# A change to a kernel

A Trainium2 kernel in raw Bass. Each change is traced through the code before it is run; then its result is given, and at the end why.

## The inputs

From the reference program:

~~~python
D_MODEL = 2048
BATCH = 1
SEQ = 256
DEPTH = 2
N_MEM = 256
MEM_HEADS = 4
MEM_HEAD_DIM = 128
MEM_WIDTH = MEM_HEADS * MEM_HEAD_DIM
MIX_WIDTH = D_MODEL
TOKEN_WIDTH = MIX_WIDTH - MEM_WIDTH
POOL_GROUPS = 4
POOL_WINDOWS = (2, 4, 8, 16)
POOL_GROUP_DIM = TOKEN_WIDTH // POOL_GROUPS
MLA_HEADS = 12
QK_NOPE_DIM = 128
QK_ROPE_DIM = 64
V_HEAD_DIM = 128
Q_LORA_RANK = 512
KV_LORA_RANK = 512
ROPE_THETA = 10000.0
Q_BLOCK = 128
MLA_SCALE = (QK_NOPE_DIM + QK_ROPE_DIM) ** -0.5
MLA_IN_WIDTH = Q_LORA_RANK + KV_LORA_RANK + QK_ROPE_DIM + MEM_WIDTH
MLA_OUT_WIDTH = MLA_HEADS * V_HEAD_DIM + MEM_WIDTH
D_FF = 5632
CONV_WIDTH = 3
N_POOL_LAYERS = (DEPTH + 1) // 2
N_MLA_LAYERS = DEPTH // 2
ALPHA = (2 * DEPTH) ** 0.25
BETA = (8 * DEPTH) ** -0.25
LN_EPS = 1e-5
RMS_EPS = 1e-6
kernel_name = "hybrid_pool_mla_memory_encoder"
~~~

The reference program's inputs, by name, type and shape:

~~~text
x: float32 [1, 256, 2048]
mem: float32 [1, 256, 2048]
positions: int32 [1, 256]
pool_w_in: float32 [1, 2048, 2048]
pool_group_w: float32 [1, 4, 384, 384]
pool_scale: float32 [1, 1536]
pool_w_out: float32 [1, 2048, 2048]
mla_w_in: float32 [1, 2048, 1600]
mla_q_norm_g: float32 [1, 512]
mla_kv_norm_g: float32 [1, 512]
mla_w_uq: float32 [1, 512, 2304]
mla_w_uk: float32 [1, 512, 1536]
mla_w_uv: float32 [1, 512, 1536]
mla_w_out: float32 [1, 2048, 2048]
mem_w_kv: float32 [2, 2048, 1024]
ln1_g: float32 [2, 2048]
ln1_b: float32 [2, 2048]
ln2_g: float32 [2, 2048]
ln2_b: float32 [2, 2048]
ffn_w_up: float32 [2, 2048, 11264]
ffn_conv_w: float32 [2, 3, 11264]
ffn_conv_b: float32 [2, 11264]
ffn_w_down: float32 [2, 5632, 2048]
~~~

## The kernel

This version passes the check below. Parts that the changes do not touch are left out, as marked.

~~~python
from contextlib import ExitStack
import concourse.bass as bass
from concourse import mybir
P = 128
F32 = mybir.dt.float32
F32R = mybir.dt.float32r
I32 = mybir.dt.int32
ALU = mybir.AluOpType
ACT = mybir.ActivationFunctionType
AX_X = mybir.AxisListType.X
RING = 4
UNIT = 1024
BANK = 512
HEAD = 128
ROPE = 64
WINDOWS = (2, 4, 8, 16)
PAD = 8
MAGIC = 1.5 * 2.0 ** 23
TWO_PI_PARTS = (6.28125, 1.9350051879882812e-03, 3.0199159819e-07)
class Steps:
    def __init__(self, engine, sem):
        self.engine, self.sem, self.n, self.turn = engine, sem, 0, 0
    def done(self, instruction):
        instruction.then_inc(self.sem, 1)
        self.n += 1
        return self.n
    def wait(self, n=None):
        self.engine.wait_ge(self.sem, (self.n if n is None else n) + self.turn)
    def loop(self, i, per_turn):
        self.first, self.per_turn = self.n, per_turn
        self.turn = i * per_turn
    def end_loop(self, turns):
        assert self.n - self.first == self.per_turn, (self.n - self.first, self.per_turn)
        self.turn = 0
        self.n = self.first + self.per_turn * turns
def encoder_trunk(nc, x, mem, positions, pool_w_in, pool_group_w, pool_scale, pool_w_out, mla_w_in,
                  mla_q_norm_g, mla_kv_norm_g, mla_w_uq, mla_w_uk, mla_w_uv, mla_w_out, mem_w_kv,
                  ln1_g, ln1_b, ln2_g, ln2_b, ffn_w_up, ffn_conv_w, ffn_conv_b, ffn_w_down, inv_freq, out):
    _, S, D = x.shape
    DEPTH = ffn_w_up.shape[0]
    FF = ffn_w_down.shape[1]
    KC = D // P
    FC = FF // P
    TB = S // P
    MEM_HEADS = mem_w_kv.shape[2] // (2 * HEAD)
    MLA_HEADS = mla_w_uk.shape[2] // HEAD
    QL = mla_w_uq.shape[1]
    LC = QL // P
    POOL_CH = D - MEM_HEADS * HEAD
    POOL_CHUNKS = POOL_CH // P
    GC = POOL_CHUNKS // len(WINDOWS)
    ALPHA = (2 * DEPTH) ** 0.25
    MEM_SCALE = HEAD ** -0.5
    MLA_SCALE = (HEAD + ROPE) ** -0.5
    assert (S, D, DEPTH, FC, MEM_HEADS, MLA_HEADS, LC) == (256, 2048, 2, 44, 4, 12, 4)
    UG = KC // 2
    DG = FC // 2
    FG = FC // 4
    U_IN0 = 2 * UG
    U_K = [0, U_IN0 + 4 * UG]
    U_GW = U_K[1] + UG
    U_OUT = [U_GW + 6, 0]
    U_V = [UG, U_OUT[0] + 4 * UG]
    U_UP = [U_V[1] + UG, 0]
    U_DOWN = [U_UP[0] + 2 * FG * UG, 0]
    U_IN1 = U_DOWN[0] + 4 * DG
    U_UQ = U_IN1 + 3 * UG + 2
    U_QR = U_UQ + 6
    U_UK = U_QR + 3
    U_UV = U_UK + 6
    U_OUT[1] = U_UV + 6
    U_UP[1] = U_OUT[1] + 4 * UG
    U_DOWN[1] = U_UP[1] + 2 * FG * UG
    U_END = U_DOWN[1] + 4 * DG
    G_IN0, G_GW, G_OUT0 = 2, 7, 10
    G_K, G_V = [0, 6], [1, G_OUT0 + 4]
# ... lines 77 to 79 left out
    G_UQ = G_IN1 + 4
    G_QR = G_UQ + 3
    G_UK = G_QR + 2
    G_UV = G_UK + 3
    G_OUT1 = G_UV + 3
    G_OUT = [G_OUT0, G_OUT1]
    G_UP = [G_UP0, G_OUT1 + 4]
    G_DOWN = [G_DOWN0, G_OUT1 + 4 + 2 * FG]
    H_K, H_IN0 = [0, 5], 1
    H_GW = H_K[1] + 1
    H_OUT = [H_GW + 3, 0]
    H_UP = [H_OUT[0] + 3, 0]
    H_DOWN = [H_UP[0] + 2 * FG, 0]
    H_IN1 = H_DOWN[0] + 3
    H_UQ = H_IN1 + 4
    H_QR = H_UQ + 3
    H_UK = H_QR + 2
# ... lines 97 to 99 left out
    kv_scratch = nc.dram_tensor("kv_scratch", (P, 8 * S), F32, kind="Internal").ap()
    with ExitStack() as ctx:
        def sb(name, shape, dt=F32):
            return ctx.enter_context(nc.sbuf_tensor(name, shape, dt))
        def sem(name):
            return ctx.enter_context(nc.semaphore(name))
# ... lines 106 to 109 left out
        KB = 1024
# ... lines 111 to 114 left out
        XY = base0
        AR = XY + KC * 2 * S * 4
        TR = AR + FC * 2 * S * 4
        assert nc.sbuf_base == TR + 3088 * 4, (nc.sbuf_base, TR)
        def at(name, shape, offset, dt=F32):
            return nc.alloc_sbuf_tensor_at(name, shape, dt, offset=offset)
# ... lines 121 to 176 left out
        ps = ctx.enter_context(nc.psum_tensor("ps", [P, 8, BANK], F32))
# ... lines 178 to 253 left out
        def bank_set(g):
            return (g % 2) * 4
        def first_cols(g, nb=4):
            return ps[:, bank_set(g):bank_set(g) + nb, 0:S]
        def second_cols(g, nb=4):
            return ps[:, bank_set(g):bank_set(g) + nb, S:2 * S]
        def stat_banks(k):
            b = bank_set(LN_AT[k][4]) + 2
            return b, b + 1
        def head_bank(l, kind, n):
            banks = ((4, 5, 6, 7, 0, 1, 2, 3), (2, 3, 0, 1, 4, 5, 6, 7))[l]
            return banks[{"scores": n % 3, "turned": 3 + n % 3, "out": 6 + n % 2}[kind]]
        def wide(t, n):
            return t.to_broadcast([P, n, S])
        LN_AT = [(0, 0, U_OUT[0], UG, G_OUT[0], H_OUT[0]), (0, 1, U_DOWN[0], DG, G_DOWN[0], H_DOWN[0]),
                 (1, 0, U_OUT[1], UG, G_OUT[1], H_OUT[1]), (1, 1, U_DOWN[1], DG, G_DOWN[1], H_DOWN[1])]
        OUT_TURN = POOL_CHUNKS // 2
        SINGLES = 4
        PIECES = [(c, 1) for c in range(SINGLES)] + [(c, 2) for c in range(SINGLES, KC, 2)]
        NP = len(PIECES)
        EARLY = 2
        U_NEXT = [U_V[1], U_IN1, U_UP[1], U_END]
        def pieces_in(j):
            return sum(c <= 2 * j + 1 for c, _ in PIECES)
        def splits_after(k, p):
            if k == 0:
                return min(U_NEXT[0] + RING + 2 + p, U_UP[0] + RING + 2)
            first_left = RING if p > 1 else RING - 1
            return U_NEXT[k] + max(first_left, min(PIECES[p][0] // 2, RING + 2 if k != 1 else KC))
        HEADS = [[("mem", h) for h in range(MEM_HEADS)],
                 [("mem", h) for h in range(MEM_HEADS)] + [("mla", h) for h in range(MLA_HEADS)]]
        HEAD0 = [0, MEM_HEADS]
        FIRST_STEPS, LAST_STEPS = range(2), [range(2, len(heads) + 3) for heads in HEADS]
        def y_chunk(l, n):
            kind, h = HEADS[l][n]
            return POOL_CHUNKS + h if kind == "mem" else h
        def n_loads(u):
            if U_QR <= u < U_QR + 3:
                return LC
            return 2 if U_GW <= u < U_GW + 6 or U_IN1 + 2 * UG <= u < U_IN1 + 2 * UG + 2 or U_UQ <= u < U_QR else 1
        def landed(u):
            return 16 * sum(n_loads(v) for v in range(u % RING, u + 1, RING))
        @block.sync
        def _(sp):
            def load(u, src, turn=0):
                s = u % RING
                if u >= RING:
                    sp.wait_ge(lo_ready, u - RING + 1 + turn)
                sp.dma_start(raw[:, s, :].rearrange("p (a b) -> p a b", a=2), src).then_inc(raw_landed[s], 16)
            def load_parts(u, parts):
                s = u % RING
                assert len(parts) == n_loads(u)
                sp.wait_ge(lo_ready, u - RING + 1)
                for cols, n, src in parts:
                    if cols is None:
                        dst = raw[:, s, :].rearrange("p (c w) -> p c w", c=8)[:, :, n * ROPE:(n + 1) * ROPE]
                    else:
                        dst = raw[:, s, cols].rearrange("p (a b) -> p a b", a=n)
                    sp.dma_start(dst, src).then_inc(raw_landed[s], 16)
            def rows(w):
                return w.rearrange("(c p) n -> p c n", p=P)
            def load_groups(u0, w, cols, n_units, first=0):
                for g, c in enumerate(cols):
                    for j in range(n_units):
                        r = 2 * ((j + first) % n_units)
                        load(u0 + g * n_units + j, rows(w)[:, r:r + 2, c:c + 512])
            def load_group_loop(u0, w, n_groups, n_units):
                with sp.Fori(0, n_groups // 2) as i:
                    for g in range(2):
                        for j in range(n_units):
                            load(u0 + g * n_units + j,
                                 rows(w)[:, 2 * j:2 * j + 2,
                                         bass.ds(i * 1024 + g * 512, 512)],
                                 i * (2 * n_units))
            for q in range(4):
                sp.dma_start(mem_rows[:, :, q * 512:(q + 1) * 512],
# ... lines 330 to 350 left out
            load_groups(U_IN0, pool_w_in[0], (POOL_CH, 0, 512, 1024), UG)
            load_groups(U_K[1], mem_w_kv[1], (0,), UG)
            for r in range(6):
                blocks = [divmod(2 * r + h, GC) for h in range(2)]
# ... lines 355 to 359 left out
            def load_ffn(l):
                with sp.Fori(0, FG) as i:
                    for h in range(2):
                        for j in range(UG):
                            load(U_UP[l] + h * UG + j,
                                 rows(ffn_w_up[l])[:, 2 * j:2 * j + 2, bass.ds(i * 512 + h * FF, 512)], i * (2 * UG))
                load_group_loop(U_DOWN[l], ffn_w_down[l], 4, DG)
# ... lines 367 to 385 left out
            load_groups(U_UK, mla_w_uk[0], (0, 512, 1024), 2)
            load_groups(U_UV, mla_w_uv[0], (0, 512, 1024), 2)
            load_groups(U_OUT[1], mla_w_out[0], (0, 512, 1024, 1536), UG, OUT_TURN)
            load_ffn(1)
# ... lines 390 to 394 left out
        def walk(eng, split):
            state = [0]
            def to(n):
                n = min(n, U_END)
                while state[0] < n:
                    u = state[0]
                    turns = (n - u) // RING
                    calm = all(landed(v + RING * (turns - 1)) - landed(v) == 16 * (turns - 1) for v in range(u, u + RING)) \
                        if turns > 1 else False
                    if turns > 1 and calm and u >= RING:
                        with eng.Fori(0, turns) as i:
                            for j in range(RING):
                                split(u + j, i * RING, i * 16)
                        state[0] += RING * turns
                    else:
                        split(u, 0, 0)
                        state[0] += 1
            def skip(n):
                state[0] = n
            return to, skip
        @block.scalar
        def _(act):
            step = Steps(act, act_step)
            def split(u, turn, turn16):
                s = u % RING
                act.wait_ge(raw_landed[s], landed(u) + turn16)
                if u >= RING:
                    act.wait_ge(units_done, u - RING + 1 + turn)
                act.activation(w_hi[:, s, :], raw[:, s, :], ACT.Copy).then_inc(hi_ready, 1)
            split_to, skip_to = walk(act, split)
            def half_out(e, g, dst, nb=4):
                split_to(e + RING)
                act.wait_ge(units_done, e)
                act.activation(dst, first_cols(g, nb), ACT.Copy).then_inc(halves, 1)
            for j in range(KC // 2):
                act.wait_ge(mem_turned, j + 1)
                act.activation(mem_hl[:, 2 * j:2 * j + 2, 0:S], ps[:, j, :].rearrange("p (a b) -> p a b", a=2),
                               ACT.Copy).then_inc(mem_hi, 1)
            split_to(RING)
            act.wait_ge(trig, 1)
            act.activation(sin_t[:, 0, :], angle[:], ACT.Sin).then_inc(trig_done, 1)
            act.wait_ge(trig, 2)
            act.activation(cos_t[:, 0, :], turns[:], ACT.Sin).then_inc(trig_done, 1)
            def memory_keys(l):
                half_out(U_K[l] + UG, G_K[l], kv_mem[l][:, 0, :].rearrange("p (a b) -> p a b", a=4))
            memory_keys(0)
            split_to(U_IN0 + RING)
            for j in range(KC // 2):
# ... lines 443 to 445 left out
                act.activation(xy[:, 2 * j:2 * j + 2, 0:S], bank, ACT.Copy).then_inc(x_hi, 1)
            def attention(l, steps):
                heads, h0 = HEADS[l], HEAD0[l]
                n = len(heads)
                for s in steps:
                    if s < n:
                        scale = MEM_SCALE if heads[s][0] == "mem" else MLA_SCALE
                        act.wait_ge(neg_max, h0 + s + 1)
                        if s >= 3:
                            act.wait_ge(probs_turned, h0 + s - 2)
                        for t in range(TB):
                            ins = act.activation(probs[l][s % 3][:, t, :], ps[:, head_bank(l, "scores", s), t * S:(t + 1) * S], ACT.Exp,
                                                 bias=soft[:, 1, 2 * s + t:2 * s + t + 1], scale=scale,
                                                 accum_out=soft[:, 2, 2 * s + t:2 * s + t + 1])
                        ins.then_inc(exps, 1)
                    if 2 <= s < n + 2:
                        h = s - 2
                        act.wait_ge(probs_turned, h0 + h + 1)
                        if h >= 2:
                            act.wait_ge(heads_out, h0 + h - 1)
                        act.activation(probs_t[l][h % 2][:].rearrange("p a b -> p (a b)"),
                                       ps[:, head_bank(l, "turned", h), :], ACT.Copy).then_inc(probs_t_ready, 1)
                    if s >= 3:
                        h = s - 3
                        act.wait_ge(heads_out, h0 + h + 1)
                        act.activation(xy[:, y_chunk(l, h), 0:S], ps[:, head_bank(l, "out", h), 0:S],
                                       ACT.Copy).then_inc(y_hi, 1)
            def layer_norm(k):
                l, which, u0, n_units, g0, _ = LN_AT[k]
                for g in range(3):
                    if g:
                        act.wait_ge(evacuated, g0 + g)
                    if g == 1:
                        split_to(u0 + 2 * n_units + 1)
                        act.wait_ge(stat_done, 3 * k + 1)
                        act.activation(shift[:], ps[:, stat_banks(k)[0], 0:S], ACT.Copy, scale=1.0 / 512) \
                            .then_inc(shift_ready, 1)
                    half_out(u0 + (g + 1) * n_units, g0 + g, first_half[k][:])
                    if g == 1:
                        for gg, dst in ((0, sum_dd[k]), (1, squares[k])):
                            split_to(u0 + 2 * n_units + RING + gg + 1)
                            act.wait_ge(shifted, 4 * k + gg + 1)
                            act.activation(dst[:], res[:, 4 * gg:4 * gg + 4, :], ACT.Square).then_inc(squared, 1)
                    if g == 2:
                        act.wait_ge(sq_used, 2 * k + 1)
                        act.wait_ge(evacuated, g0 + 3)
                        act.activation(squares[k][:], res[:, 8:12, :], ACT.Square).then_inc(squared, 1)
                step.wait()
                step.done(act.activation(sqrt_warm[:], eps[:], ACT.Sqrt))
                split_to(u0 + 4 * n_units + RING - 1)
                act.wait_ge(sq_used, 2 * k + 2)
                for h in range(2):
                    act.wait_ge(shifted, 4 * k + 3 + h)
                    act.activation(squares[k][:, 2 * h:2 * h + 2, :], res[:, 12 + 2 * h:14 + 2 * h, :],
                                   ACT.Square).then_inc(squared, 1)
                if k == 0:
                    split_to(U_NEXT[0] + RING + 1)
                act.wait_ge(var_ready, k + 1)
                act.activation(std[:], var[:], ACT.Sqrt, bias=eps[:, 0:1]).then_inc(std_ready, 1)
                if k == 0:
                    split_to(U_NEXT[0] + RING + 2)
                gain, bias = ln_col[:, 2 * which, l, :], ln_col[:, 2 * which + 1, l, :]
                def add_bias(p):
                    c = PIECES[p][0]
                    if k < 3:
                        act.wait_ge(x_ready, KC // 2 + NP * k + p + 1)
                    act.activation(res[:, c, :], res[:, c, :], ACT.Identity, bias=bias[:, c:c + 1]).then_inc(affine, 1)
                for p, (c0, n) in enumerate(PIECES):
                    if p == SINGLES and k < 3:
                        add_bias(p - 1)
                    act.wait_ge(normed, NP * k + p + 1)
                    if n == 2:
                        for c in range(c0, c0 + n):
                            ins = act.activation(res[:, c, :], res[:, c, :], ACT.Identity, scale=gain[:, c:c + 1],
                                                 bias=bias[:, c:c + 1])
                        ins.then_inc(affine, 1)
                        if k < 3:
                            act.wait_ge(affine, NP * k + p + 1)
                            act.activation(xy[:, c0:c0 + n, 0:S], res[:, c0:c0 + n, :], ACT.Copy).then_inc(x_hi, 1)
                    elif k == 3:
                        add_bias(p)
                    else:
                        act.activation(xy[:, c0, 0:S], res[:, c0, :], ACT.Identity, bias=bias[:, c0:c0 + 1]) \
                            .then_inc(x_hi, 1)
                        if p:
                            add_bias(p - 1)
                    split_to(splits_after(k, p))
            def ffn(l):
                u0 = U_UP[l]
                A = RING + 2
                split_to(u0 + A)
                act.wait_ge(pad_zero, l + 1)
                act.activation(silu_warm[:], eps[:], ACT.Silu)
                with act.Fori(0, FG) as i:
                    def ahead(a, b):
                        for j in range(a, b):
                            split(u0 + j, i * (2 * UG), i * (2 * UG // RING * 16))
                    ahead(A, UG + RING)
                    act.wait_ge(units_done, i * (2 * UG) + (u0 + UG))
                    act.activation(h_pad[:, :, 1:S + 1], first_cols(G_UP[l]), ACT.Copy).then_inc(halves, 1)
                    ahead(UG + RING, UG + A + 4)
                    act.wait_ge(conv_gate, i + (FG * l + 1))
                    act.activation(gate[:], gate[:], ACT.Silu).then_inc(silu_done, 1)
                    ahead(UG + A + 4, 2 * UG + RING)
                    act.wait_ge(units_done, i * (2 * UG) + (u0 + 2 * UG))
                    act.activation(h_pad[:, :, 1:S + 1], first_cols(G_UP[l] + 1), ACT.Copy).then_inc(halves, 1)
                    ahead(2 * UG + RING, 2 * UG + A)
                    act.wait_ge(product, i + (FG * l + 1))
                    act.wait_ge(kv_saved, 16)
                    act.activation(act_hl[:, bass.ds(i * 4, 4), 0:S], val[:], ACT.Copy).then_inc(act_hi, 1)
                skip_to(u0 + A + 2 * FG * UG)
            half_out(U_IN0 + UG, G_IN0, q_mem[0][:])
            act.wait_ge(pads_ready, 1)
            for g in range(3):
                half_out(U_IN0 + (2 + g) * UG, G_IN0 + 1 + g, u_pad[:, 4 * g:4 * g + 4, PAD:PAD + S])
            for k in range(len(WINDOWS)):
                if k == 3:
                    split_to(U_K[1] + 6 + RING)
                    attention(0, FIRST_STEPS)
                    memory_keys(1)
                    attention(0, LAST_STEPS[0])
                split_to(min(U_K[1] + RING + 3 * k, U_GW + RING))
                act.wait_ge(pool_diff, k + 1)
                act.activation(pooled[:, GC * k:GC * k + GC, 0:S], u_pad[:, GC * k:GC * k + GC, PAD:PAD + S],
                               ACT.Copy).then_inc(pool_hi, 1)
            for g in range(3):
                split_to(U_GW + 2 * (g + 1) + RING - 1)
                act.wait_ge(units_done, U_GW + 2 * (g + 1))
                if g == 2:
                    act.wait_ge(pool_y_ready, 1)
                for b in range(4):
                    ins = act.activation(y_pool[g % 2][:, b, :], ps[:, bank_set(G_GW + g) + b, 0:S], ACT.Copy,
                                         scale=misc_col[:, 4 * g + b:4 * g + b + 1])
# ... lines 579 to 603 left out
            def swap_halves(g, src, dst, quarters=range(4)):
                act.wait_ge(evacuated, g + 1)
                for q in quarters:
                    r, w = 32 * (q ^ 1), 32 * q
                    ins = act.activation(dst[w:w + 32, :, :], src[r:r + 32, :, :], ACT.Copy)
                ins.then_inc(swapped, 1)
            e = U_IN1
            latent_norm(0, e + UG, G_IN1, POOL_CHUNKS)
            latent_norm(1, e + 2 * UG, G_IN1 + 1, POOL_CHUNKS + LC)
            half_out(e + 2 * UG + 2, G_IN1 + 2, k_rope[:], 1)
            swap_halves(G_IN1 + 2, k_rope, k_swap)
            half_out(U_UQ, G_IN1 + 3, q_mem[1][:])
            for g in range(3):
                half_out(U_UQ + 2 * (g + 1), G_UQ + g, q_nope[:, 4 * g:4 * g + 4, :])
            half_out(U_QR + 2, G_QR, q_rope[:, 0:4, :])
            half_out(U_QR + 3, G_QR + 1, q_rope[:, 4:6, :], 2)
            for g in range(3):
                half_out(U_UK + 2 * (g + 1), G_UK + g, k_nope[:, 4 * g:4 * g + 4, :])
                if g < 2:
                    swap_halves(G_QR + 1, q_rope, q_swap, (2 * g, 2 * g + 1))
            split_to(U_UV + 4 + RING)
            attention(1, FIRST_STEPS)
            split_to(U_OUT[1] + RING)
            attention(1, LAST_STEPS[1])
            layer_norm(2)
            ffn(1)
            layer_norm(3)
            for j in range(KC // 2):
                act.wait_ge(final_turned, j + 1)
                act.activation(out_rows[:, :, 2 * j * P:(2 * j + 2) * P],
                               ps[:, j, :].rearrange("p (t b) -> p t b", t=2), ACT.Copy).then_inc(out_copied, 1)
        @block.vector
        def _(dve):
            step = Steps(dve, dve_step)
            def split(u, turn, turn16):
                s = u % RING
                dve.wait_ge(hi_ready, u + 1 + turn)
                dve.tensor_tensor(w_lo[:, s, :], raw[:, s, :], w_hi[:, s, :], ALU.subtract).then_inc(lo_ready, 1)
            split_to, skip_to = walk(dve, split)
            def add_half(e, g, h, dst, nb=4):
                split_to(e + RING)
                dve.wait_ge(halves, h + 1)
                dve.tensor_tensor(dst, dst, second_cols(g, nb), ALU.add).then_inc(evacuated, 1)
            def rows_out(e, g, dst):
                split_to(e + RING)
                dve.wait_ge(units_done, e)
                b = bank_set(g)
                dve.tensor_copy(dst, ps[:, b:b + TB, :]).then_inc(evacuated, 1)
            for j in range(KC // 2):
                dve.wait_ge(mem_hi, j + 1)
                dve.tensor_tensor(mem_hl[:, 2 * j:2 * j + 2, S:2 * S], ps[:, j, :].rearrange("p (a b) -> p a b", a=2),
                                  mem_hl[:, 2 * j:2 * j + 2, 0:S], ALU.subtract).then_inc(mem_ready, 1)
            split_to(RING)
            dve.wait_ge(pos_landed, 32)
            for q in range(4):
                step.done(dve.memset(sign[32 * q:32 * q + 32, :], -1.0 if q % 2 == 0 else 1.0))
            step.done(dve.tensor_copy(turns[:], pos_i[:]))
            step.wait()
            step.done(dve.tensor_scalar(angle[:], turns[:], freq[:, 0:1], None, ALU.mult))
# ... lines 663 to 678 left out
            def heads_of(t):
                return t.rearrange("p (a b) -> p a b", a=4)
            def memory_keys(l):
                add_half(U_K[l] + UG, G_K[l], H_K[l], heads_of(kv_mem[l][:, 0, :]))
            def memory_values(l):
                rows_out(U_V[l] + UG, G_V[l], kv_mem[l][:, 1, :].rearrange("p (a b) -> p a b", a=TB))
            memory_keys(0)
            memory_values(0)
            def x_lo(c, n, src):
                dve.tensor_tensor(xy[:, c:c + n, S:2 * S], src, xy[:, c:c + n, 0:S], ALU.subtract).then_inc(x_ready, 1)
# ... lines 689 to 697 left out
            dve.tensor_copy(misc_col[:], ps[:, 2, P:P + POOL_CHUNKS + 2 * LC]).then_inc(params_ready, 1)
            def attention(l, steps):
                heads, h0 = HEADS[l], HEAD0[l]
                n = len(heads)
                for s in steps:
                    if s < n:
                        scale = MEM_SCALE if heads[s][0] == "mem" else MLA_SCALE
                        c = slice(2 * s, 2 * s + TB)
                        dve.wait_ge(scores_ready, h0 + s + 1)
                        scores = ps[:, head_bank(l, "scores", s), :].rearrange("p (a b) -> p a b", a=TB)
                        step.done(dve.tensor_reduce(soft[:, 0, c], scores, AX_X, ALU.max))
                        step.wait()
                        dve.tensor_scalar(soft[:, 1, c], soft[:, 0, c], -scale, None, ALU.mult).then_inc(neg_max, 1)
                    if 1 <= s <= n:
                        c = slice(2 * (s - 1), 2 * (s - 1) + TB)
                        dve.wait_ge(exps, h0 + s)
                        step.done(dve.reciprocal(soft[:, 3, c], soft[:, 2, c]))
                        step.wait()
                        for t in range(TB):
                            i = 2 * (s - 1) + t
                            ins = dve.tensor_scalar(probs[l][(s - 1) % 3][:, t, :], probs[l][(s - 1) % 3][:, t, :],
                                                    soft[:, 3, i:i + 1], None, ALU.mult)
                        ins.then_inc(probs_ready, 1)
                    if s >= 3:
                        h = s - 3
                        dve.wait_ge(y_hi, h0 + h + 1)
                        y = xy[:, y_chunk(l, h), :]
                        dve.tensor_tensor(y[:, S:2 * S], ps[:, head_bank(l, "out", h), 0:S], y[:, 0:S], ALU.subtract) \
                            .then_inc(y_ready, 1)
            def layer_norm(k):
                l, which, u0, n_units, g0, h0 = LN_AT[k]
                def chunks(g):
                    return res[:, 4 * g:4 * g + 4, :]
                alpha = dict(scalar=ALPHA, op0=ALU.mult)
                shift4 = wide(shift[:].unsqueeze(1), 4)
                for g in range(3):
                    split_to(u0 + (g + 1) * n_units + RING)
                    dve.wait_ge(halves, h0 + g + 1)
                    if g < 2:
                        step.done(dve.scalar_tensor_tensor(out=chunks(g), in0=chunks(g), in1=second_cols(g0 + g),
                                                           op1=ALU.add, **alpha))
                    else:
                        step.done(dve.tensor_tensor(chunks(g), chunks(g), second_cols(g0 + g), ALU.add))
                    step.wait()
                    dve.tensor_tensor(chunks(g), chunks(g), first_half[k][:], ALU.add).then_inc(evacuated, 1)
                    dve.wait_ge(evacuated, g0 + g + 1)
                    if g == 0:
                        step.done(dve.tensor_tensor(fold_b[:], res[:, 0:2, :], res[:, 2:4, :], ALU.add))
                        step.wait()
                        dve.tensor_tensor(fold_a[:], fold_b[:, 0, :], fold_b[:, 1, :], ALU.add).then_inc(col_sum, 1)
                    if g == 1:
                        dve.wait_ge(shift_ready, k + 1)
                        for gg in range(2):
                            dve.tensor_tensor(chunks(gg), chunks(gg), shift4, ALU.subtract).then_inc(shifted, 1)
                        split_to(u0 + 2 * n_units + RING + 1)
                        for gg in (2, 3):
                            step.done(dve.scalar_tensor_tensor(out=chunks(gg), in0=chunks(gg), in1=shift4,
                                                               op1=ALU.subtract, **alpha))
                        split_to(u0 + 2 * n_units + RING + 2)
                        dve.wait_ge(shifted, 4 * k + 2)
                        step.done(dve.tensor_tensor(sum_d[k][:], chunks(0), chunks(1), ALU.add))
# ... lines 759 to 768 left out
                dve.tensor_tensor(sum_dd[k][:, 0, :], fold_b[:, 0, :], fold_b[:, 1, :], ALU.add) \
                    .then_inc(sums_ready, 1)
                e = u0 + 4 * n_units
                split_to(e + RING - 1)
                dve.wait_ge(units_done, e)
# ... lines 774 to 806 left out
                def normalise(p):
                    c0, n = PIECES[p]
                    if p >= EARLY:
                        dve.wait_ge(centred, (NP - EARLY) * k + p - EARLY + 1)
                    if n == 1:
                        ins = dve.scalar_tensor_tensor(out=res[:, c0, :], in0=res[:, c0, :],
                                                       scalar=gain[:, c0:c0 + 1], in1=rstd[:],
                                                       op0=ALU.mult, op1=ALU.mult)
                    else:
                        piece = res[:, c0:c0 + n, :]
                        ins = dve.tensor_tensor(piece, piece, wide(rstd[:].unsqueeze(1), n), ALU.mult)
                    ins.then_inc(normed, 1)
                def remainder(p):
                    if k == 3:
                        return
                    c0, n = PIECES[p]
                    dve.wait_ge(x_hi, KC // 2 + NP * k + p + 1)
                    if n == 1:
                        dve.scalar_tensor_tensor(out=xy[:, c0, S:2 * S], in0=res[:, c0, :],
                                                 scalar=bias[:, c0:c0 + 1], in1=xy[:, c0, 0:S],
                                                 op0=ALU.add, op1=ALU.subtract).then_inc(x_ready, 1)
                    else:
                        x_lo(c0, n, res[:, c0:c0 + n, :])
                    split_to(splits_after(k, p))
# ... lines 831 to 841 left out
            def ffn(l):
                u0 = U_UP[l]
                A = RING + 2
                split_to(u0 + A)
                dve.memset(h_pad[:, :, 0:1], 0.0)
                dve.memset(h_pad[:, :, S + 1:S + 2], 0.0).then_inc(pad_zero, 1)
                def convolve(dst, chunk, between=lambda: None):
                    def col(t, b):
                        return conv_col[:, l, t, bass.ds(chunk + b, 1)]
                    done = [step.done(dve.tensor_scalar(dst[:, b, :], h_pad[:, b, 1:S + 1], col(1, b), col(3, b),
                                                        ALU.mult, ALU.add)) for b in range(4)]
                    for t in (0, 2):
                        between()
                        for b in range(4):
                            step.wait(done[b])
                            done[b] = step.done(dve.scalar_tensor_tensor(
                                out=dst[:, b, :], in0=h_pad[:, b, t:t + S], scalar=col(t, b), in1=dst[:, b, :],
                                op0=ALU.mult, op1=ALU.add))
                with dve.Fori(0, FG) as i:
                    step.loop(i, 24)
                    at_ = [A]
                    def ahead(n):
                        for j in range(at_[0], n):
                            split(u0 + j, i * (2 * UG), 0)
                        at_[0] = n
                    def hidden(half):
                        g = G_UP[l] + half
                        dve.wait_ge(halves, i * 2 + (H_UP[l] + half + 1))
                        dve.tensor_tensor(h_pad[:, :, 1:S + 1], h_pad[:, :, 1:S + 1], second_cols(g), ALU.add) \
                            .then_inc(evacuated, 1)
                        dve.wait_ge(evacuated, i * 2 + (g + 1))
# ... lines 873 to 879 left out
                    convolve(val, i * 4 + FC, lambda: ahead(at_[0] + 1))
                    assert at_[0] == 2 * UG + A
                    dve.wait_ge(silu_done, i + (FG * l + 1))
                    step.wait()
                    dve.tensor_tensor(val[:], val[:], gate[:], ALU.mult).then_inc(product, 1)
                    dve.wait_ge(act_hi, i + (FG * l + 1))
                    a = act_hl[:, bass.ds(i * 4, 4), :]
                    dve.tensor_tensor(a[:, :, S:2 * S], val[:], a[:, :, 0:S], ALU.subtract).then_inc(act_ready, 1)
                step.end_loop(FG)
                skip_to(u0 + A + 2 * FG * UG)
            add_half(U_IN0 + UG, G_IN0, H_IN0, q_mem[0][:])
            for g in range(3):
                add_half(U_IN0 + (2 + g) * UG, G_IN0 + 1 + g, H_IN0 + 1 + g, u_pad[:, 4 * g:4 * g + 4, PAD:PAD + S])
            for k in range(len(WINDOWS)):
                if k == 3:
                    split_to(U_K[1] + 6 + RING)
                    attention(0, FIRST_STEPS)
                    memory_keys(1)
                    attention(0, LAST_STEPS[0])
                split_to(min(U_K[1] + RING + 3 * k, U_GW + RING))
                u = u_pad[:, GC * k:GC * k + GC, PAD:PAD + S]
                dve.wait_ge(windowed, k + 1)
                dve.tensor_tensor(u, win[(k + 1) % 2][:, :, PAD:PAD + S], u, ALU.subtract).then_inc(pool_diff, 1)
                dve.wait_ge(pool_hi, k + 1)
                p = pooled[:, GC * k:GC * k + GC, :]
                dve.tensor_tensor(p[:, :, S:2 * S], u, p[:, :, 0:S], ALU.subtract).then_inc(pooled_ready, 1)
            for g in range(3):
                split_to(U_GW + 2 * (g + 1) + RING - 1)
                dve.wait_ge(halves, H_GW + g + 1)
                yp = y_pool[g % 2]
                for b in range(4):
# ... lines 911 to 942 left out
            def rotate(n, t, swap, width):
                dve.wait_ge(swapped, (1, 3)[n - 1])
                step.done(dve.tensor_tensor(t[:], t[:], cos_t[:].to_broadcast([P, width, S]), ALU.mult))
                step.done(dve.tensor_tensor(swap[:], swap[:], sin_t[:].to_broadcast([P, width, S]), ALU.mult))
                step.wait()
                dve.tensor_tensor(t[:], t[:], swap[:], ALU.add).then_inc(rope_ready, 1)
            latent_norm(0, U_IN1 + UG, G_IN1, H_IN1)
            latent_norm(1, U_IN1 + 2 * UG, G_IN1 + 1, H_IN1 + 1)
            add_half(U_IN1 + 2 * UG + 2, G_IN1 + 2, H_IN1 + 2, k_rope[:], 1)
            dve.wait_ge(trig_done, 2)
            rotate(1, k_rope, k_swap, 1)
            add_half(U_UQ, G_IN1 + 3, H_IN1 + 3, q_mem[1][:])
            for g in range(3):
                add_half(U_UQ + 2 * (g + 1), G_UQ + g, H_UQ + g, q_nope[:, 4 * g:4 * g + 4, :])
            add_half(U_QR + 2, G_QR, H_QR, q_rope[:, 0:4, :])
            add_half(U_QR + 3, G_QR + 1, H_QR + 1, q_rope[:, 4:6, :], 2)
            for g in range(3):
                add_half(U_UK + 2 * (g + 1), G_UK + g, H_UK + g, k_nope[:, 4 * g:4 * g + 4, :])
            for g in range(3):
                rows_out(U_UV + 2 * (g + 1), G_UV + g, v_mla[:, :, 512 * g:512 * g + 512])
                if g == 0:
                    rotate(2, q_rope, q_swap, MLA_HEADS // 2)
                if g == 1:
                    attention(1, FIRST_STEPS)
            split_to(U_OUT[1] + RING)
            attention(1, LAST_STEPS[1])
            layer_norm(2)
            ffn(1)
            layer_norm(3)
        @block.gpsimd
        def _(pool):
            step = Steps(pool, pool_step)
            step.done(pool.memset(ident[:], 0.0))
            step.wait()
            step.done(pool.affine_select(out=ident[:], in_=ident[:], compare_op=ALU.not_equal, fill=1.0, base=0,
                                         pattern=[[-1, P]], channel_multiplier=1))
            step.wait()
            pool.memset(ones[:], 1.0).then_inc(consts_ready, 1)
# ... lines 981 to 1021 left out
        def _(pe):
            def multiply(u, g, rhs, chunks, nb=4, width=512, first=False, last=False, turn=0, narrow=False):
                s, b0 = u % RING, bank_set(g)
                pe.wait_ge(lo_ready, u + 1 + turn)
                for c in range(chunks):
                    x_hl = rhs(c)
                    end = last and c == chunks - 1
                    for b in range(nb):
                        at_ = c * width + b * P
                        hi, lo = w_hi[:, s, at_:at_ + P], w_lo[:, s, at_:at_ + P]
                        bank = ps[:, b0 + b, :]
                        if narrow:
                            pe.matmul(bank[:, 0:S], hi, x_hl[:, 0:S], start=first and c == 0, stop=False)
                            pe.matmul(bank[:, 0:S], hi, x_hl[:, S:2 * S], start=False, stop=False)
                            ins = pe.matmul(bank[:, 0:S], lo, x_hl[:, 0:S], start=False, stop=end)
                        elif end:
                            pe.matmul(bank[:, S:2 * S], lo, x_hl[:, 0:S], start=False, stop=False)
                            ins = pe.matmul(bank, hi, x_hl, start=False, stop=True)
                        else:
                            pe.matmul(bank, hi, x_hl, start=first and c == 0, stop=False)
                            ins = pe.matmul(bank[:, S:2 * S], lo, x_hl[:, 0:S], start=False, stop=False)
                ins.then_inc(units_done, 1)
# ... lines 1044 to 1056 left out
            def banks_free(g, turn=0):
                pe.wait_ge(evacuated, g - 1 + turn)
            def xy_chunk(j):
                return lambda c: xy[:, 2 * j + c, :]
            def column_sums(bank, src):
                return pe.matmul(ps[:, bank, 0:S], ones[:], src, start=True, stop=True)
            pe.wait_ge(consts_ready, 1)
            for j in range(KC // 2):
# ... lines 1065 to 1069 left out
                ins.then_inc(mem_turned, 1)
            def memory_group(u, g, kind, units=range(UG)):
                for j in units:
                    pe.wait_ge(mem_ready, j + 1)
                    (multiply, multiply_rows)[kind](u + j, g, lambda c: mem_hl[:, 2 * j + c, :], 2,
                                                    first=j == 0, last=j == UG - 1)
            for kind in range(2):
                pe.wait_ge(mem_ready, 4 * (kind + 1))
                memory_group((U_K, U_V)[kind][0], kind, kind)
            pe.wait_ge(evacuated, 1)
            pe.wait_ge(x_landed, 16)
# ... lines 1081 to 1099 left out
            def attention(l, steps):
                heads, h0 = HEADS[l], HEAD0[l]
                n = len(heads)
                kv = (kv_mem[0], kv_back)[l]
                for s in steps:
                    if s < n:
                        kind, h = heads[s]
                        if kind == "mla" and h == 0:
                            pe.wait_ge(rope_ready, 2)
                        if s >= 3:
                            pe.wait_ge(exps, h0 + s - 2)
                        q = q_mem[l][:, h, :] if kind == "mem" else q_nope[:, h, :]
                        k = kv[:, 0, h * S:(h + 1) * S] if kind == "mem" else k_nope[:, h, :]
                        for t in range(TB):
                            bank = ps[:, head_bank(l, "scores", s), t * S:(t + 1) * S]
                            rot = kind == "mla"
                            ins = pe.matmul(bank, q[:, t * P:(t + 1) * P], k, start=True, stop=not rot)
                            if rot:
                                r = ROPE * (h % 2)
                                ins = pe.matmul(bank, q_rope[r:r + ROPE, h // 2, t * P:(t + 1) * P],
                                                k_rope[r:r + ROPE, 0, :], start=False, stop=True)
                        ins.then_inc(scores_ready, 1)
                    if s == 2:
                        pe.wait_ge(evacuated, (G_GW, G_OUT[1])[l])
                    if 2 <= s < n + 2:
                        h = s - 2
                        pe.wait_ge(probs_ready, h0 + h + 1)
                        if h >= 3:
                            pe.wait_ge(probs_t_ready, h0 + h - 2)
                        for m in range(TB):
                            for t in range(TB):
                                ins = pe.transpose(ps[:, head_bank(l, "turned", h), m * S + t * P:m * S + (t + 1) * P],
                                                   probs[l][h % 3][:, t, m * P:(m + 1) * P], ident[:])
                        ins.then_inc(probs_turned, 1)
                    if s >= 3:
                        n_, (kind, h) = s - 3, heads[s - 3]
                        pe.wait_ge(probs_t_ready, h0 + n_ + 1)
                        if n_ >= 2:
                            pe.wait_ge(y_ready, h0 + n_ - 1)
                        for m in range(TB):
                            v = kv[:, 1, m * 512 + h * HEAD:m * 512 + (h + 1) * HEAD] if kind == "mem" \
                                else v_mla[:, m, h * HEAD:(h + 1) * HEAD]
                            ins = pe.matmul(ps[:, head_bank(l, "out", n_), 0:S], v, probs_t[l][n_ % 2][:, m, :],
                                            start=m == 0, stop=m == TB - 1)
                        ins.then_inc(heads_out, 1)
            def early_sums(k):
                b_d, b_dd = stat_banks(k)
                pe.wait_ge(sums_ready, 2 * k + 2)
                pe.matmul(ps[:, b_d, 0:S], ones[:], fold_a[:], start=True, stop=False)
                pe.matmul(ps[:, b_dd, 0:S], ones[:], sum_dd[k][:, 0, :], start=True, stop=False)
            def last_sums(k):
                for i, (bank, rows_) in enumerate(zip(stat_banks(k), ((sum_d[k], (0, 1)), (squares[k], (0, 2))))):
                    for h in range(2):
                        pe.wait_ge(tail_sum, 4 * k + 2 * i + h + 1)
                        ins = pe.matmul(ps[:, bank, 0:S], ones[:], rows_[0][:, rows_[1][h], :], start=False, stop=h == 1)
                    ins.then_inc(stat_done, 1)
# ... lines 1156 to 1228 left out
                    for j in range(DG - RING, DG):
                        multiply(u + j, gg, lambda c: act_hl[:, 2 * j + c, :], 2, last=j == DG - 1,
                                 narrow=g == 3)
                last_sums(k)
            pe.wait_ge(params_ready, 4)
            for g in range(4):
                banks_free(G_IN0 + g)
                for j in range(UG):
                    if g == 0:
                        pe.wait_ge(x_ready, j + 1)
                        if j == 0:
                            pe.wait_ge(x_ready, 8)
                    multiply(U_IN0 + g * UG + j, G_IN0 + g, xy_chunk(j), 2, first=j == 0, last=j == UG - 1)
            banks_free(G_K[1])
            memory_group(U_K[1], G_K[1], 0, range(6))
            pe.wait_ge(evacuated, G_K[1])
            attention(0, FIRST_STEPS)
            memory_group(U_K[1], G_K[1], 0, range(6, UG))
            attention(0, LAST_STEPS[0])
            pe.wait_ge(probs_t_ready, HEAD0[1])
            for r in range(6):
                u, g = U_GW + r, G_GW + r // 2
                s = u % RING
                if r == 2:
                    pe.wait_ge(y_ready, HEAD0[1])
                if r % 2 == 0:
                    banks_free(g)
                pe.wait_ge(lo_ready, u + 1)
                for h in range(2):
                    w, b = divmod(2 * r + h, GC)
                    pe.wait_ge(pooled_ready, w + 1)
                    bank = ps[:, bank_set(g) + 2 * (r % 2) + h, :]
# ... lines 1261 to 1309 left out
                        bank, xc = ps[:, b0 + b, :], qn_hl[:, c, :]
                        if c == LC - 1:
                            pe.matmul(bank[:, S:2 * S], lo, xc[:, 0:S], start=False, stop=False)
                            ins = pe.matmul(bank, hi, xc, start=False, stop=True)
                        else:
                            pe.matmul(bank, hi, xc, start=c == 0, stop=False)
                            pe.matmul(bank[:, S:2 * S], lo, xc[:, 0:S], start=False, stop=False)
                ins.then_inc(units_done, 1)
            pe.wait_ge(latent_ready, 2)
            for n in range(3):
                banks_free(G_UK + n)
                for j in range(2):
                    multiply(U_UK + 2 * n + j, G_UK + n, lambda c: kvn_hl[:, 2 * j + c, :], 2, first=j == 0, last=j == 1)
            for n in range(3):
                if n == 2:
                    pe.wait_ge(evacuated, G_UV)
                    pe.wait_ge(kv_loaded, 16)
                    attention(1, FIRST_STEPS)
                banks_free(G_UV + n)
                for j in range(2):
                    multiply_rows(U_UV + 2 * n + j, G_UV + n, lambda c: kvn_hl[:, 2 * j + c, :], 2,
                                  first=j == 0, last=j == 1)
            pe.wait_ge(evacuated, G_UV + 2)
            attention(1, LAST_STEPS[1])
            mix_out(1)
            ffn(1)
            pe.wait_ge(var_ready, 4)
            pe.wait_ge(evacuated, G_DOWN[1] + 4)
            for j in range(KC // 2):
# ... lines 1339 to 1344 left out
LN_EPS = 1e-5
RMS_EPS = 1e-6
_INS = ["x", "mem", "positions", "pool_w_in", "pool_group_w", "pool_scale", "pool_w_out", "mla_w_in", "mla_q_norm_g",
        "mla_kv_norm_g", "mla_w_uq", "mla_w_uk", "mla_w_uv", "mla_w_out", "mem_w_kv", "ln1_g", "ln1_b", "ln2_g",
        "ln2_b", "ffn_w_up", "ffn_conv_w", "ffn_conv_b", "ffn_w_down"]
def kernel(**inputs):
# ... lines 1351 to 1356 left out
    for name in _INS:
        a = _np.ascontiguousarray(inputs[name])
        arrays[f"in_{name}_dram"] = a
        args.append(nc.dram_tensor(f"in_{name}_dram", a.shape, _mybir.dt.from_np(a.dtype), kind="ExternalInput").ap())
    half = ROPE // 2
    freqs = _np.float32(10000.0) ** (-_np.arange(0, ROPE, 2, dtype=_np.float32) / _np.float32(ROPE))
    arrays["rotary_freq"] = _np.ascontiguousarray(_np.tile(freqs, P // half).reshape(P, 1).astype(_np.float32))
    args.append(nc.dram_tensor("rotary_freq", (P, 1), _mybir.dt.float32, kind="ExternalInput").ap())
    shape = inputs["x"].shape
    args.append(nc.dram_tensor("out_0_dram", shape, _mybir.dt.float32, kind="ExternalOutput").ap())
# ... lines 1367 to 1370 left out
~~~

## The check

Each version is built for the chip and then run in the instruction-level simulator with its race detector on. The run must end, and the outputs must be finite and agree with the reference within bounds. A version can fail by a data race, a semaphore race, a deadlock, NaN or inf, wrong values, a read of memory that it has not written, or a refusal by the build. The simulator fills memory that was never written with NaN and refuses most reads of bytes that still belong to an earlier tile.

## Change 1, to the kernel above

~~~diff
--- before.py
+++ after.py
@@ -423,7 +423,7 @@
                 act.activation(w_hi[:, s, :], raw[:, s, :], ACT.Copy).then_inc(hi_ready, 1)
             split_to, skip_to = walk(act, split)
             def half_out(e, g, dst, nb=4):
-                split_to(e + RING)
+                split_to(e + RING - 1)
                 act.wait_ge(units_done, e)
                 act.activation(dst, first_cols(g, nb), ACT.Copy).then_inc(halves, 1)
             for j in range(KC // 2):
@@ -559,9 +559,9 @@
             for g in range(3):
                 half_out(U_IN0 + (2 + g) * UG, G_IN0 + 1 + g, u_pad[:, 4 * g:4 * g + 4, PAD:PAD + S])
             for k in range(len(WINDOWS)):
+                if k == 2:
+                    attention(0, FIRST_STEPS)
                 if k == 3:
-                    split_to(U_K[1] + 6 + RING)
-                    attention(0, FIRST_STEPS)
                     memory_keys(1)
                     attention(0, LAST_STEPS[0])
                 split_to(min(U_K[1] + RING + 3 * k, U_GW + RING))
@@ -621,7 +621,7 @@
                 half_out(U_UK + 2 * (g + 1), G_UK + g, k_nope[:, 4 * g:4 * g + 4, :])
                 if g < 2:
                     swap_halves(G_QR + 1, q_rope, q_swap, (2 * g, 2 * g + 1))
-            split_to(U_UV + 4 + RING)
+            split_to(U_UV + 2 + RING)
             attention(1, FIRST_STEPS)
             split_to(U_OUT[1] + RING)
             attention(1, LAST_STEPS[1])
@@ -641,11 +641,11 @@
                 dve.tensor_tensor(w_lo[:, s, :], raw[:, s, :], w_hi[:, s, :], ALU.subtract).then_inc(lo_ready, 1)
             split_to, skip_to = walk(dve, split)
             def add_half(e, g, h, dst, nb=4):
-                split_to(e + RING)
+                split_to(e + RING - 1)
                 dve.wait_ge(halves, h + 1)
                 dve.tensor_tensor(dst, dst, second_cols(g, nb), ALU.add).then_inc(evacuated, 1)
             def rows_out(e, g, dst):
-                split_to(e + RING)
+                split_to(e + RING - 1)
                 dve.wait_ge(units_done, e)
                 b = bank_set(g)
                 dve.tensor_copy(dst, ps[:, b:b + TB, :]).then_inc(evacuated, 1)
@@ -891,9 +891,9 @@
             for g in range(3):
                 add_half(U_IN0 + (2 + g) * UG, G_IN0 + 1 + g, H_IN0 + 1 + g, u_pad[:, 4 * g:4 * g + 4, PAD:PAD + S])
             for k in range(len(WINDOWS)):
+                if k == 2:
+                    attention(0, FIRST_STEPS)
                 if k == 3:
-                    split_to(U_K[1] + 6 + RING)
-                    attention(0, FIRST_STEPS)
                     memory_keys(1)
                     attention(0, LAST_STEPS[0])
                 split_to(min(U_K[1] + RING + 3 * k, U_GW + RING))
@@ -961,9 +961,9 @@
             for g in range(3):
                 rows_out(U_UV + 2 * (g + 1), G_UV + g, v_mla[:, :, 512 * g:512 * g + 512])
                 if g == 0:
+                    attention(1, FIRST_STEPS)
+                if g == 1:
                     rotate(2, q_rope, q_swap, MLA_HEADS // 2)
-                if g == 1:
-                    attention(1, FIRST_STEPS)
             split_to(U_OUT[1] + RING)
             attention(1, LAST_STEPS[1])
             layer_norm(2)
@@ -1119,7 +1119,7 @@
                                 ins = pe.matmul(bank, q_rope[r:r + ROPE, h // 2, t * P:(t + 1) * P],
                                                 k_rope[r:r + ROPE, 0, :], start=False, stop=True)
                         ins.then_inc(scores_ready, 1)
-                    if s == 2:
+                    if s == 3:
                         pe.wait_ge(evacuated, (G_GW, G_OUT[1])[l])
                     if 2 <= s < n + 2:
                         h = s - 2
@@ -1240,10 +1240,10 @@
                             pe.wait_ge(x_ready, 8)
                     multiply(U_IN0 + g * UG + j, G_IN0 + g, xy_chunk(j), 2, first=j == 0, last=j == UG - 1)
             banks_free(G_K[1])
-            memory_group(U_K[1], G_K[1], 0, range(6))
+            memory_group(U_K[1], G_K[1], 0, range(4))
             pe.wait_ge(evacuated, G_K[1])
             attention(0, FIRST_STEPS)
-            memory_group(U_K[1], G_K[1], 0, range(6, UG))
+            memory_group(U_K[1], G_K[1], 0, range(4, UG))
             attention(0, LAST_STEPS[0])
             pe.wait_ge(probs_t_ready, HEAD0[1])
             for r in range(6):
@@ -1321,7 +1321,7 @@
                 for j in range(2):
                     multiply(U_UK + 2 * n + j, G_UK + n, lambda c: kvn_hl[:, 2 * j + c, :], 2, first=j == 0, last=j == 1)
             for n in range(3):
-                if n == 2:
+                if n == 1:
                     pe.wait_ge(evacuated, G_UV)
                     pe.wait_ge(kv_loaded, 16)
                     attention(1, FIRST_STEPS)
~~~

### Trace

**Step 1. The hunks in order.**
- ACT `half_out`: `split_to(e + RING)` becomes `e + RING - 1`. It touches `w_hi`, `hi_ready`, and through it `halves`.
- ACT pool loop: `attention(0, FIRST_STEPS)` moves from k = 3 to k = 2, and `split_to(U_K[1] + 6 + RING)` goes. It touches `probs[0]`, `soft`, `exps`.
- ACT: `split_to(U_UV + 4 + RING)` becomes `U_UV + 2 + RING`.
- DVE `add_half` and `rows_out`: split one unit less. They touch `w_lo`, `lo_ready`, `evacuated`.
- DVE pool loop: the same move as on ACT.
- DVE value loop: `attention(1, FIRST_STEPS)` moves to g = 0, `rotate(2, ...)` to g = 1.
- PE attention: the `evacuated` wait moves from s = 2 to s = 3.
- PE: `range(6)` / `range(6, UG)` becomes `range(4)` / `range(4, UG)`.
- PE: `attention(1, FIRST_STEPS)` moves from n = 2 to n = 1.

**Step 2. Numbers.** KC = 16, so UG = 8; FC = 44, so DG = 22 and FG = 11; RING = 4. ACT's split of unit u waits `units_done >= u - 3` and gives one `hi_ready`. DVE's split of unit u waits `hi_ready >= u + 1`. So after `split_to(n)` on ACT, `hi_ready` reaches n and no more.

**Step 3. The moved PE wait, layer 0.** Could a PSUM bank be used before its group is evacuated? The layer 0 banks are scores 4, 5, 6, turned 7, 0, 1, and out 2, 3. Group G_K[1] = 6 uses banks 0 to 3. At s = 2 PE writes scores bank 6 and turned bank 7, covered by `pe.wait_ge(evacuated, G_K[1])`, which frees group 5 in banks 4 to 7. At s = 3 the scores go to bank 4. Then the wait for `evacuated >= G_GW = 7` stands ahead of the transpose into bank 0 and the output in bank 2. No conflict.

**Step 4. The moved PE wait, layer 1.** The scores banks are 2, 3, 0, turned 1, 4, 5, and out 6, 7. G_UV's base is in left-out lines; the printed numbering suggests G_IN1 = 41, so G_UV = 53 would use banks 4 and 5, 54 banks 0 and 1, and 55 banks 4 and 5. Scores at s = 0 and 1 (banks 2, 3) need group 52 gone, and `evacuated >= G_UV` gives that. At s = 2, banks 0 and 1 need group 54 gone, given by `evacuated >= G_UV + 2`. At s = 3, bank 4 needs group 55 gone, and the moved wait for G_OUT[1] precedes that transpose. This ordering holds under that numbering.

**Step 5. `range(4)` and the removed split.** Do ACT and DVE supply enough units before the attention at k = 2? The last `half_out` before the loop has e = U_K[1], so it splits to U_K[1]+3. The k = 0 trip reaches U_K[1]+4 and k = 1 reaches U_K[1]+7. PE needs four units before its first steps. ACT's split of U_K[1]+6 needs `units_done >= U_K[1]+3`, which those four units supply. PE does not wait for `exps` at s < 3, so it proceeds to units 4 to 7; k = 2 then splits to U_K[1]+10. No cycle is found here.

**Step 6. The value loop.** After n = 0, PE issues the scores. ACT splits to U_UV+6, whose last unit needs `units_done >= U_UV+2`, met by n = 0. DVE evacuates group G_UV, having split to U_UV+5, then serves neg_max and exps. PE's n = 1 needs `lo_ready >= U_UV+4`, which is there. `rope_ready >= 2` is first asked at s = 4, after DVE's later `rotate`. Whether `probs[0]` or `probs[1]` shares bytes with `u_pad` or `q_swap` lies in the left-out layout and stays undecided. The issue of the `kv_loaded` load is left out as well.

**Step 7. One unit less in `half_out`, paired with `add_half`.** Where DVE's partner is `add_half`, both sides now stop at e + 3, so DVE asks only for `hi_ready >= e + 3`, which ACT produced before `halves`. Unit e + 2 on ACT needs `units_done >= e - 1`. This pairing is consistent.

**Step 8. `half_out` called from `layer_norm`.** Does DVE's partner also stop at e + 3? It does not call `add_half`. The printed DVE loop is

`split_to(u0 + (g + 1) * n_units + RING)`
`dve.wait_ge(halves, h0 + g + 1)`

and the diff leaves it unchanged. With e = u0 + n_units at g = 0, DVE must split units through e + 3, and unit e + 3 waits `hi_ready >= e + 4`. This stands before the wait on `halves` and before the `evacuated` increment of group g0.

On ACT, g = 0 runs `half_out(u0 + n_units, g0, ...)`, which now does `split_to(e + 3)`. `hi_ready` is e + 3, and `halves` rises. The next trip, g = 1, begins with `act.wait_ge(evacuated, g0 + g)`, that is g0 + 1, before any further split. The increment to g0 + 1 is exactly DVE's pending add for group g0.

So ACT waits for DVE's evacuation, and DVE waits for an `hi_ready` that ACT would post only after that wait. Formerly ACT split through e + 3 in `half_out`, so `hi_ready` reached e + 4 and the pair closed.

**Step 9. Could ACT already be further ahead?** Unit e + 3 on ACT needs `units_done >= e`, the whole first group. For k = 2 the lines before it are printed: `split_to(U_OUT[1] + RING)`, the attention (which splits nothing), then `layer_norm(2)`. State is U_OUT[1]+4, and e + 3 = U_OUT[1]+11, so `half_out` stops at 11 where DVE needs 12. `hi_ready` has its only printed increment in ACT's `split`, and the DVE count u + 1 agrees with one per unit. For k = 0, lines 579 to 603 are partly left out, so the first instance may be there or at k = 2; for k = 2 no unseen line is needed. PE cannot break the cycle, since it neither posts `hi_ready` nor `evacuated`.

In numbers for k = 0, with u0 = U_OUT[0]: U_IN0 = 16, U_K[1] = 48, U_GW = 56, U_OUT[0] = 62, e = 70. ACT stops at `hi_ready` = 73 and waits `evacuated >= 11`; DVE waits `hi_ready >= 74`.

**Step 10. Remaining places.** For g = 1, ACT would split to e + 5 and e + 6 after `half_out` without waiting for `evacuated` first, though `shifted` is asked between; it is not reached. `ffn` uses its own `ahead` and is unaffected by `half_out`.

**Step 11. Weighing.** The PSUM reorderings are ordered by printed waits. Possible sharing of `probs` with other buffers cannot be decided from the printed lines and is only possible. The circular wait between ACT and DVE in `layer_norm` holds on every schedule, since each side's wait precedes its own posting in program order. The expected result is a hang in the first layer norm, at the latest in the third.

Verdict before the run: it deadlocks (chance of passing: 3 in 100).

### Result

The version deadlocked.

~~~text
DeadlockException: Deadlock detected!
simulate(): machine quiescent with 42 timeline(s) still parked — deadlock:
  core 0 I-1922: parked on SemWait { wait: SyncWait { sync_type: semaphore, id: 108, ant_name: Some("evacuated"), wait_mode: sem_ge_imm, wait_value: Some(11), wait_reg: None }, receive_overhead_ns: 4 }
  core 0 I-303: parked on SemWait { wait: SyncWait { sync_type: semaphore, id: 105, ant_name: Some("lo_ready"), wait_mode: sem_ge_imm, wait_value: Some(74), wait_reg: None }, receive_overhead_ns: 0 }
  core 0 I-3763: parked on SemWait { wait: SyncWait { sync_type: semaphore, id: 104, ant_name: Some("hi_ready"), wait_mode: sem_ge_reg, wait_value: None, wait_reg: Some("DVE_tmp_3760") }, receive_overhead_ns: 7 }
  core 0 I-5707: parked on SemWait { wait: SyncWait { sync_type: semaphore, id: 150, ant_name: Some("squared"), wait_mode: sem_ge_imm, wait_value: Some(2), wait_reg: None }, receive_overhead_ns: 35 }
  core 0 I-7157: parked on SemWait { wait: SyncWait { sync_type: semaphore, id: 105, ant_name: Some("lo_ready"), wait_mode: sem_ge_imm, wait_value: Some(74), wait_reg: None }, receive_overhead_ns: 29 }
[cut]
~~~

## Trying a fix

Step 8 found this fault. Line I-1922 is ACT at `evacuated` 11; I-303 and I-7157 wait for `lo_ready` 74; I-3763 is DVE at `hi_ready`, its value held in a register. The printed message is cut. `half_out` must supply `hi_ready` e + 4 before returning.

~~~diff
--- before.py
+++ after.py
@@ -427,4 +427,5 @@
                 act.wait_ge(units_done, e)
                 act.activation(dst, first_cols(g, nb), ACT.Copy).then_inc(halves, 1)
+                split_to(e + RING)
             for j in range(KC // 2):
                 act.wait_ge(mem_turned, j + 1)
~~~

`halves` still comes after one split less. Unit e + 3 then needs `units_done >= e`, which `half_out` has already awaited, and its load needs only `lo_ready >= e`. DVE can therefore finish its split and post `evacuated`. All callers are served, likely including the left-out `latent_norm`. Everything after the first layer norm has yet to run: the earlier layer 1 attention, `kv_loaded` and buffers that may share bytes could hide a second fault, so some doubt remains. Chance of passing: 77 in 100.

The patched version passed the check.

The run confirms that posting `hi_ready` e + 4 before `half_out` returns breaks the cycle; it was not run on a chip. "`half_out` must supply" is too strong: DVE's `split_to(u0 + (g + 1) * n_units + RING)` could have asked for one unit less. The patch gives up the shorter lead on return, also for callers paired with `add_half`, which do not need unit e + 3 there. The `latent_norm` remark guesses at left-out lines; no run tested the other hunks alone.

## Why change 1 failed

The rule is in the code: on one engine, a wait must not precede an increment on which, through another engine, that same wait depends. Before change 1, ACT split unit e + 3 inside `half_out`, ahead of its next `evacuated` wait, and that protected DVE's unchanged `split_to` line. The program itself holds the cycle, so a chip would hang too (not run).

The trace in hindsight. Step 8 decided it, and step 9 gave the exact figures, which agree with the code. The message shows the wait for 11; its waits for `lo_ready` 74 fit a DVE stopped at unit 73, whose `hi_ready` value it does not print. Step 9 left open whether the first norm or the third hangs, because of left-out lines; the wait for 11, G_OUT0 + 1, settles the first. Step 4 inferred G_UV = 53 from the printed numbering, and step 6 left the sharing of `probs` and the `kv_loaded` load undecided. The failing run stops before the layer 1 places, but the patched version keeps these reorderings and passed the check; the lines that would show why are left out.

To carry over. When a shared helper is made to run fewer units ahead on one engine, list all its callers and check that the partner loop on the other engine, which may not use the paired helper, does not still demand the dropped unit before it posts what the first engine waits for ahead of supplying that unit.
